# A change to a kernel

A Trainium2 kernel in raw Bass. Each change is traced through the code before it is run; then its result is given, and at the end why.

## The inputs

From the reference program:

~~~python
D_MODEL = 1024
BATCH = 1
SEQ = 512
DEPTH = 2
HEAD_DIM = 64
ROPE_DIMS = HEAD_DIM // 4
ROPE_THETA = 500000.0
Q_BLOCK = 128
CONV_W = 3
CONV_WIDTH = 512
DIFF_HEADS = 4
DIFF_V_DIM = 2 * HEAD_DIM
NSA_HEADS = 8
NSA_GROUPS = 2
NSA_HPG = NSA_HEADS // NSA_GROUPS
CMP_BLOCK = 32
CMP_STRIDE = 16
SEL_BLOCK = 64
SEL_TOPK = 16
N_LOCAL_SEL = 2
WINDOW = 512
PHI_HIDDEN = 128
BRANCH_WIDTH = 512
N_BRANCHES = 3
D_FF = 2816
ALPHA = (2 * DEPTH) ** 0.25
BETA = (8 * DEPTH) ** -0.25
LN_EPS = 1e-5
NEG = -1e30
BIG = 1e30
COL_SIZES = (CONV_WIDTH, CONV_WIDTH, CONV_WIDTH,
             DIFF_HEADS * 2 * HEAD_DIM, DIFF_HEADS * 2 * HEAD_DIM, DIFF_HEADS * DIFF_V_DIM,
             NSA_HEADS * HEAD_DIM, 6 * NSA_GROUPS * HEAD_DIM, N_BRANCHES * NSA_HEADS,
             N_BRANCHES * D_MODEL)
D_IN = sum(COL_SIZES)
SPLIT_POINTS = tuple(int(c) for c in np.cumsum(COL_SIZES)[:-1])
N_MIXERS = 2
N_A_LAYERS = (DEPTH + 1) // 2
N_B_LAYERS = DEPTH // 2
RMS_EPS = 1e-6
def setup_inputs(seed=0):
    out = dict(first_inputs(seed))
    for name, value in second_inputs(seed + 1).items():
        if name != "x":
            out[name + "_2"] = value
    return out
def setup_inputs(seed=0):
    import zlib
    import numpy as np
    out = dict(_drawn_inputs(seed))
    spreads = {}
    factors = {'diff_lambda': 2.957,
     'diff_subln': 6.569,
     'ffn_conv_b': 3.234,
     'a_gate_b_2': 8.0,
     'b_w1_2': 8.0,
     'b_w2_2': 8.0,
     'b_a0_2': 3.055,
     'b_a1_2': 3.023,
     'b_a2_2': 3.154,
     'b_gn_b_2': 8.0,
     'nsa_cmp_pos': 4.416,
     'a_conv_b_2': 3.256,
     'a_b_out_2': 3.48}
    for name, (base, spread) in spreads.items():
        noise = np.random.default_rng([zlib.crc32(name.encode()), seed]).standard_normal(out[name].shape)
        drawn = base * np.exp(spread * noise) if base else spread * noise
        out[name] = __import__('jax').numpy.asarray(drawn.astype(out[name].dtype))
    for name, factor in factors.items():
        out[name] = (out[name] * factor).astype(out[name].dtype)
    return out
~~~

## The kernel

This version passes the check below. Parts that the changes do not touch are left out, as marked.

~~~python
import concourse.bass as bass
from concourse import mybir
from concourse.alu_op_type import AluOpType as ALU
from contextlib import ExitStack
import math
import numpy as np
F32 = mybir.dt.float32
F32R = mybir.dt.float32r
ACT = mybir.ActivationFunctionType
AXX = mybir.AxisListType.X
P = 128
S = 512
D = 1024
KT = D // P
ST = S // P
DEPTH = 2
HD = 64
# ... lines 18 to 29 left out
RING = 4
CHUNK = 8 * P
# ... lines 32 to 73 left out
RC = S // P
QU = 4
CH = 64
NC = S // CH
RU = NC * KT // QU
U_WO = 3
SUB = 32
# ... lines 81 to 88 left out
C_TAIL = B_MFF + 2 * (C_HUP + C_HDN)
# ... lines 90 to 97 left out
B_R = B_V + KT
B_RWO = B_R + KT
B_TAIL1 = B_RWO + C_RWO
N_CHUNKS = B_TAIL1 + C_TAIL
SPLIT_RUNS = ((B_LRU, C_LRU_IN), (B_LRU_OUT, C_LRU_OUT + C_TAIL), (B_RWO, C_RWO + C_TAIL))
# ... lines 103 to 120 left out
for _name, _n in (("mask1", 2 * CH), ("mask2", 2 * CH), ("upper", SUB), ("lower", SUB), ("reset", S), ("ones", P), ("sel", NHR + 30)):
# ... lines 122 to 152 left out
def build(nc, a, out, stop=None):
    ctx = ExitStack()
    with ctx:
# ... lines 156 to 167 left out
        def over(name, first, n, dt=F32):
            return nc.alloc_sbuf_tensor_at(name, [P, n, S], dt, offset=arena_base + first * S * 4)[:]
        ring, RL = both("ring", [P, RING, CHUNK])
# ... lines 171 to 174 left out
        Z = over("Z", 16, 28)
        PROB, PT = Z[:, 0:8, :], Z[:, 8:12, :]
        Y, YL = over("Y", 44, 12), over("Y_lo", 44, 12, F32R)
# ... lines 178 to 190 left out
        RS = sb("RS", [P, S])
# ... lines 192 to 205 left out
        MEMT, CST2T, RELU = over("MEM", 64, 4), over("CST2", 68, 4), over("RELU", 68, 4)
# ... lines 207 to 210 left out
        SOLVE_TMP = nc.alloc_sbuf_tensor_at("SOLVE_TMP", [P, 2 * P], F32, offset=const_base)
        GSIG = sb("GSIG", [P, ST, 3, NH])
        CST = sb("CST", [P, NCST])
# ... lines 214 to 229 left out
        landed = [sem(f"landed{j}") for j in range(RING)]
        used = sem("used")
# ... lines 232 to 283 left out
        MID = CST[:, lane0:lane0 + 3 * KT * NC].rearrange("p (a n c) -> p a n c", a=3, n=KT)
        MN = MEMT.rearrange("p t n -> p (t n)").rearrange("p (k s) -> p k s", k=KT)
        CST2 = CST2T.rearrange("p t n -> p (t n)")
# ... lines 287 to 298 left out
        TURNING = [t.rearrange("p n s -> p (n s)").rearrange("p (l i c x) -> p l i c x", l=2, i=2, c=NC)
                   for t in (Y[:, 0:KT, :], Z[:, 8:16, :], Z[:, 16:24, :], YL[:, 0:KT, :])]
        BH, KH, VH, OUT_LOW = [[t[:, n // QU, n % 2, :, n % QU // 2 * CH:n % QU // 2 * CH + CH] for n in range(KT)] for t in TURNING]
        def by_chunk(x):
            return x.rearrange("p (c t) -> p c t", c=NC)
# ... lines 304 to 309 left out
        STAGE = Y[:, 11, :].rearrange("p (i c h t) -> p i c h t", i=2, c=RC, h=2)
        SOLVE = Z[:, 24:28, :].rearrange("p k s -> p (k s)").rearrange("p (i s t) -> p i s t", i=2, s=SUB)
        DIAG = [t.rearrange("p (e n t) -> p e n t", e=2, n=KT)[:, e]
                for t in (VSGF[:, 0:S], VSGF[:, S:2 * S], LEF[:, 0:S], LEF[:, S:2 * S]) for e in range(2)]
        BLOCKS = [Y[:, 8, i * QU * SUB:(i + 1) * QU * SUB].rearrange("p (q t) -> p q t", q=QU) for i in range(4)]
        ZI = CSF[:, 2 * QU * HD:2 * QU * HD + QU * SUB].rearrange("p (q t) -> p q t", q=QU)
        XT0 = CSF[:, 2 * QU * HD + QU * SUB:3 * QU * HD + QU * SUB]
        PU = RS[:].rearrange("p (a q i) -> p a q i", a=2, q=QU)
# ... lines 318 to 320 left out
        TMP = [RS[:], over("TMP", 72, 1)[:, 0, :]]
        LANES = []
        for L in range(2):
            if L == 0:
                g1, g2, bktok, vtok, xt = Y[:, 11, :], TMP[1], Y[:, 9, :], SOLVE_TMP[:, 0:QU * HD], XT0
            else:
                g1, g2, bktok, vtok, xt = Z[:, 24, :], Z[:, 25, :], Z[:, 26, :], Z[:, 27, 0:QU * HD], Z[:, 27, QU * HD:2 * QU * HD]
            LANES.append(dict(
                g1=g1.rearrange("p (q a t) -> p q a t", q=QU, a=2), g2=g2.rearrange("p (q a t) -> p q a t", q=QU, a=2),
                bktok=bktok.rearrange("p (a i e c) -> p a i e c", a=2, i=QU // 2, e=2),
                vtok=vtok.rearrange("p (i e c) -> p i e c", i=QU // 2, e=2), xt=xt.rearrange("p (q t) -> p q t", q=QU),
# ... lines 332 to 337 left out
        TOK_BK, TOK_V, KEY = twin(0, 0, 2 * P), ps[:, 0, 2 * P:4 * P], twin(0, 0, 2 * P)
        DECAY, BELOW, OFF = twin(2, 0, 2 * P), ps[:, 2, 3 * P:4 * P], ps[:, 2, 2 * P:3 * P]
        RIGHT, SOL, NEXT, OUTP = twin(4, 0, P), twin(4, P, 2 * P), twin(4, 2 * P, 3 * P), twin(6, 0, P)
# ... lines 341 to 347 left out
        def cst2(name, i=0, n=None):
            c, m = C2COL[name]
            return CST2[:, c + i:c + (m if n is None else i + n)]
# ... lines 351 to 376 left out
        lru_ea = sem("lru_ea")
        lru_m = sem("lru_m")
        scaled = sem("scaled")
        mq = sem("mq")
        mv = sem("mv")
        m_sc, m_max, m_exp, m_p, m_tr, m_pt, m_o = [sem(f"m_{k}") for k in ("sc", "max", "exp", "p", "tr", "pt", "o")]
        src_hi, src_lo = sem("src_hi"), sem("src_lo")
        mem_hi, mem_lo = sem("mem_hi"), sem("mem_lo")
        mup_r = sem("mup_r")
        mup = sem("mup")
        mix = sem("mix")
        rkv = sem("rkv")
        lora = sem("lora")
        lw = sem("lw")
        la = sem("la")
        kk = {k: sem(f"kk_{k}") for k in ("sum", "root", "cast", "done")}
        cum = sem("cum")
        rw = {k: sem(f"rw_{k}") for k in (
            "lora_a", "g2", "exp", "hat", "gram", "ext", "cut", "out0", "out1", "in", "solved", "back", "diag", "r", "prod", "bonus", "bv", "bias",
# ... lines 396 to 402 stand in the diff
        @block.sync
        def _(sp):
            for j in range(RING):
                sp.dma_start(ring[:, j, :], a["weights"][j]).then_inc(landed[j], 16)
                if j < 2:
                    for h in (2 * j, 2 * j + 1):
                        two = slice(2 * h, 2 * h + 2)
# ... lines 410 to 420 stand in the diff
                sp.dma_start(out[:, n:n + 2, :], X[:, n:n + 2, :]).then_inc(out_done, 16)
            sp.wait_ge(out_done, KT // 2 * 16)
        @block.tensor
        def _(pe):
            mm = nc.tensor.matmul
            def arrived(quad, j):
                pe.wait_ge(landed[j], quad * 16 + 16)
            def three(o, lh, ll, rh, rl, start, stop):
                mm(o, lh, rh, start=start, stop=False)
                mm(o, ll, rh, start=False, stop=False)
                return mm(o, lh, rl, start=False, stop=stop)
            def warm(bank, n, t=CST):
                for _ in range(n):
                    mm(ps[:, bank, :], cst("mean"), t[:, 0:S], start=True, stop=True)
            def tile(t, k):
                return t[k] if isinstance(t, list) else t[:, k, :]
            def w(j, k):
                return ring[:, j, k * P:k * P + P]
            def wh(j, k):
# ... lines 440 to 573 left out
            for l in range(DEPTH):
# ... lines 575 to 581 left out
                with pe.Fori(1, Z_DQ // RING) as i:
# ... lines 583 to 605 left out
                warm(7, 2)
# ... lines 607 to 693 left out
                warm(6, 2)
                spread(l, 0)
                warm(7, 2)
                first_quad(W0 + n_split(B_UP), 0, XH, XL, x1, l * KT, 1, (up_c, l * C_UP))
                with pe.Fori(1, C_UP // RING) as i:
# ... lines 699 to 721 left out
                warm(6, 2)
                spread(l, 1)
                warm(7, 2)
# ... lines 725 to 744 left out
            def gemm(first, tiles, hi, lo, free, base, src, bank=0, event=None, before=None, skewed=False, second=None, third=None, lanes=RING - 1, late=None):
# ... lines 746 to 768 left out
                if tiles > done * RING:
                    with pe.Fori(done, tiles // RING) as i:
# ... lines 771 to 773 left out
            def tail(l):
# ... lines 775 to 791 left out
                warm(0, 2)
# ... lines 793 to 827 left out
                warm(4, 2)
# ... lines 829 to 838 left out
                warm(1, 1)
                rms_spread(4 + 6 * l)
                warm(2, 3)
                for h in range(2):
                    U = B + B_MFF + h * (C_HUP + C_HDN)
                    gemm(U, C_HUP, AH, NL, mup_r, l * F2T + h * HALF, SRC[f"up{l}"] if h == 0 else None, 4, 5 + 6 * l if h == 0 else None)
                    with pe.Fori(0, 2) as i:
# ... lines 846 to 856 left out
                if l == 1:
                    warm(6, 3)
# ... lines 859 to 880 left out
            warm(3, 3)
# ... lines 882 to 907 left out
            def head_cast(bank, n):
                for b in range(ST):
                    for e in range(2):
                        own = b * 32 + 2 * n + e
                        ins = mm(ps[e * HD:e * HD + HD, bank, b * P:b * P + P], cst("ident")[:, own:own + 1].to_broadcast([P, HD]), ROWS,
# ... lines 913 to 928 left out
            for k in range(KT):
                ins = mm(ps[0:HD, 4, :], ring[:, 0, k * HD:k * HD + HD], MIX[1][k], start=(k == 0), stop=(k == KT - 1))
            ins.then_inc(lora, 1)
            pe.wait_ge(mix, 3 * KT)
            for k in range(KT):
                ins = mm(ps[HD:P, 5, :], ring[:, 0, 512 + k * HD:512 + k * HD + HD], MIX[0][k], start=(k == 0), stop=(k == KT - 1))
# ... lines 935 to 947 left out
            def lora_tiles(first, end):
                for n in range(first, end):
# ... lines 950 to 952 left out
                    mm(ps[:, 1 + n % 3, :], ring[0:HD, 2, n * P:n * P + P], TW, start=True, stop=True).then_inc(lora, 1)
                    ins = mm(ps[:, 4 + n % 3, :], ring[HD:P, 2, n * P:n * P + P], TA_, start=True, stop=True)
                    ins.then_inc(rw["lora_a"] if n < KT - 1 else used, 1)
            def value_tile(n, first=0, end=KT):
                c = B_V + n
                if first == 0:
                    pe.wait_ge(rkv, KT + n + 1)
                    arrived(c // RING, c % RING)
                for k in range(first, end):
                    ins = mm(ps[:, c % 4, :], w(c % RING, k), MIX[0][k], start=(k == 0), stop=(k == KT - 1))
                if end == KT:
                    ins.then_inc(used, 1)
                return ins
            lora_tiles(0, 3)
            pe.wait_ge(mix, 5 * KT)
            value_tile(0, 0, 3)
            lora_tiles(3, 5)
            value_tile(0, 3, 5)
            lora_tiles(5, KT)
            pe.wait_ge(rw["g2"], 1)
            value_tile(0, 5, 6).then_inc(used, 1)
            value_tile(0, 6)
            pe.wait_ge(lw, KT)
            pe.wait_ge(la, 3 + KT)
            pe.wait_ge(kk["root"], 2)
            def kk_cast(n):
                if n >= 2:
                    pe.wait_ge(kk["done"], n - 1)
                head_cast(4 + n % 2, n).then_inc(kk["cast"], 1)
            def diagonal_grams(n):
                pe.wait_ge(rw["hat"], n + 1)
                if n >= 1:
                    pe.wait_ge(rw["ext"], n)
                for c in range(NC):
                    own, t = slice(c % 2 * HD, c % 2 * HD + HD), slice(c * CH, c * CH + CH)
                    for h in range(2):
                        rows = slice(h * HD, h * HD + HD)
                        ins = mm(ps[own, 6 + h, t], BH[n][rows, c, :], AR[rows, 1, n, t], start=True, stop=True)
                ins.then_inc(rw["gram"], 1)
            kk_cast(0)
            kk_cast(1)
            value_tile(1)
            kk_cast(2)
# ... lines 996 to 1010 stand in the diff
            kk_cast(7)
            value_tile(5, 4)
            value_tile(6, 0, 4)
            diagonal_grams(5)
            value_tile(6, 4)
            diagonal_grams(6)
            value_tile(7)
            diagonal_grams(7)
            pe.wait_ge(mix, 6 * KT)
            def bonus(n):
                pe.wait_ge(rw["prod"], n + 1)
                if n >= 2:
                    pe.wait_ge(rw["bv"], n - 1)
                mm(ps[:, 4 + n % 2, :], cst2("ones"), TMP[n % 2], start=True, stop=True).then_inc(rw["bonus"], 1)
            for n in range(KT):
                c = B_R + n
                if n < RING:
                    pe.wait_ge(rkv, 2 * KT + n + 1)
                else:
                    pe.wait_ge(rw["r"], n - RING + 1)
                arrived(c // RING, c % RING)
                for k in range(KT):
                    ins = mm(ps[:, c % 4, :], w(c % RING, k), MIX[1][k], start=(k == 0), stop=(k == KT - 1))
# ... lines 1034 to 1043 stand in the diff
            def heads(first=0, end=QU // 2):
                for i in range(first, end):
                    for e, b in ((0, 0), (1, 1), (1, 0), (0, 1)):
                        yield i, e, b, slice(e * HD, e * HD + HD), slice(b * HD, b * HD + HD)
            def turn_tokens(u):
                B, n0, t, c = unit(u)
                for i in range(QU // 2):
                    x = slice(i * P, i * P + P)
                    for src, dst in zip(TURNING, (TOK_BK[:, 0, x], TOK_BK[:, 1, x], TOK_V[:, x])):
                        ins = nc.tensor.transpose(dst, src[:, u % 2, i, c, :], cst("ident"))
                ins.then_inc(rw["tr"], 1)
            def grams(src, u, dst):
                B, n0, t, c = unit(u)
                for i, e, b, rows, own in heads():
                    n = n0 + 2 * b + i
                    ins = mm(dst[own, e, i * 2 * CH:i * 2 * CH + 2 * CH].rearrange("p (a t) -> p a t", a=2), src[n][rows, c, :],
                             AR[rows, :, n, t], start=True, stop=True)
                return ins
            def decay_grams(u):
                if u >= 3:
                    pe.wait_ge(rw["out"], u - 2)
                grams(BH, u, DECAY).then_inc(rw["g1"], 1)
            def key_grams(u):
                pe.wait_ge(rw["tok"], u + 1)
                grams(KH, u, KEY).then_inc(rw["g2g"], 1)
            def blocks_below(u):
                B, n0, t, c = unit(u)
                pe.wait_ge(rw["g1m"], u + 1)
# ... lines 1072 to 1078 stand in the diff
                B, n0, t, c = unit(u)
                pe.wait_ge(rw["xd"], u + 1)
                pe.wait_ge(rw["zc"], u + 1)
                for q in range(QU):
                    for b in (0, HD):
                        ins = mm(OFF[b:b + SUB, q * SUB:q * SUB + SUB], ZI[b + SUB:b + HD, q, :],
                                 B["xd"][b + SUB:b + HD, q, :], start=True, stop=True)
                ins.then_inc(rw["xt1"], 1)
            def key_parts(u):
                B, n0, t, c = unit(u)
                pe.wait_ge(rw["g2m"], u + 1)
                pe.wait_ge(rw["yc"], u)
                for a, dst in ((1, RIGHT), (0, OUTP)):
                    for i, e, b, rows, own in heads():
                        ins = mm(dst[own, e, i * HD:i * HD + HD], B["g2"][own, 2 * e + i, a, :], B["vtok"][own, i, e, :],
                                 start=(i == 0), stop=False)
                ins.then_inc(rw["kp"], 1)
            def state_parts(u):
                B, n0, t, c = unit(u)
                pe.wait_ge(rw["kp"], u + 1)
                if c >= 1:
                    pe.wait_ge(rw["sh"], u - 1)
                for i, e, b, rows, own in heads():
                    mm(RIGHT[own, e, i * HD:i * HD + HD], AR[rows, 1, n0 + 2 * b + i, t], B["sh"][rows, 2 * b + i, :], start=False,
                       stop=(i == QU // 2 - 1))
                for i, e, b, rows, own in heads():
                    ins = mm(OUTP[own, e, i * HD:i * HD + HD], AR[rows, 0, n0 + 2 * b + i, t], B["sh"][rows, 2 * b + i, :],
                             start=False, stop=False)
                ins.then_inc(rw["p"], 1)
            def solution(u):
                B, n0, t, c = unit(u)
                pe.wait_ge(rw["xt1c"], u + 1)
# ... lines 1111 to 1117 stand in the diff
                pe.wait_ge(rw["utc"], u + 1)
                for i, e, b, rows, own in heads():
                    ins = mm(OUTP[own, e, i * HD:i * HD + HD], B["g1"][own, 2 * e + i, 0, :], PU[own, 1, 2 * e + i, :], start=False,
                             stop=(i == QU // 2 - 1))
                ins.then_inc(rw["y"], 1)
                if c < NC - 1:
                    for pair in (0, 1):
                        for i, e, b, rows, own in heads(pair, pair + 1):
                            mm(NEXT[rows, b, i * HD:i * HD + HD], B["bktok"][own, 0, i, e, :], PU[own, 1, 2 * e + i, :], start=True, stop=False)
                        for i, e, b, rows, own in heads(pair, pair + 1):
                            ins = mm(NEXT[rows, b, i * HD:i * HD + HD], B["bktok"][own, 1, i, e, :], B["vtok"][own, i, e, :], start=False, stop=True)
                    ins.then_inc(rw["s"], 1)
            def turn_output(u):
                pe.wait_ge(rw["yn"], u + 1)
                TURNED = turned_at(u)[0]
                for i in range(QU // 2):
                    ins = nc.tensor.transpose(TURNED[:, i::QU // 2, :], YTOK[u % 2][:, 2 * i:2 * i + 2, :].rearrange("p e x -> p (e x)"), cst("ident"))
                ins.then_inc(rw["yt"], 1)
            def gate(u):
                B, n0, t, c = unit(u)
                GATED = turned_at(u)[1]
                if u >= 1:
# ... lines 1140 to 1152 stand in the diff
                state_parts(u)
                if after:
                    turn_tokens(u + 1)
                solution(u)
                if after:
                    decay_grams(u + 1)
                outputs(u)
                if after:
                    blocks_below(u + 1)
                    key_grams(u + 1)
                    inverse(u + 1)
                if u >= 1:
                    gate(u - 1)
                    turn_output(u - 1)
                if after:
                    key_parts(u + 1)
            pe.wait_ge(rw["yc"], RU - 1)
            warm(0, 2)
            def last_turned():
                gate(RU - 1)
                turn_output(RU - 1)
                warm(6, 2)
            gemm(B_RWO, C_RWO, AH, OUT_LOW, t_ready, 32, SRC["rwo"], before=(QU, last_turned), skewed=True,
# ... lines 1176 to 1179 left out
        def _(act):
            av = nc.scalar.activation
            def round_chunk(quad, j):
                act.wait_ge(landed[j], quad * 16 + 16)
                av(RH[:, j, :], ring[:, j, :], ACT.Copy).then_inc(w_hi, 1)
            def ahead(quad, j, end=None):
                if end is None or quad * RING + j + 3 < end:
# ... lines 1187 to 1241 left out
            for l in range(DEPTH):
# ... lines 1243 to 1265 left out
                with act.Fori(1, Z_DQ // RING) as i:
                    for j in range(RING):
                        act.wait_ge(used, C + i * RING + (j + 1))
                        ahead(Q + i, j)
                        av(Z[:, bass.ds(i * RING + j, 1), :], ps[:, j:j + 1, :], ACT.Copy).then_inc(zc, 1)
# ... lines 1271 to 1386 left out
                def up(i, first):
                    for e in range(2):
                        act.wait_ge(up_h, l * FT + i * 2 + (e + 1))
                        for v in range(2):
# ... lines 1391 to 1395 left out
                            av(T1[:, j, :], ps[:, j, :], ACT.Identity, bias=PAR[:, bass.ds(f + PCOL["up_b"][0], 1)],
                               scale=PAR[:, bass.ds(f + (PCOL["up_w"][0] + 2 * 2 * FT), 1)]).then_inc(up_a, 1)
# ... lines 1398 to 1400 left out
                with act.Fori(1, C_UP // RING) as i:
# ... lines 1402 to 1419 left out
            def split_in(residual, gain, first=0, end=KT + 1):
                for n in range(first, end):
# ... lines 1422 to 1446 left out
            def copies(first, tiles, dst, at, done, func=ACT.Copy, cols=S, bias=None, bank=0, split=True, end=None):
                def quad(i):
                    for j in range(RING):
                        act.wait_ge(used, i * RING + (first + j + 1))
                        if split:
                            ahead(i + first // RING, j, end)
                        kw = {} if bias is None else {"bias": PAR2[:, bass.ds(i * RING + (bias + j), 1)]}
                        av(dst[:, bass.ds(i * RING + (at + j), 1), :], ps[:, bank + j:bank + j + 1, 0:cols], func, **kw).then_inc(done, 1)
                with act.Fori(0, tiles // RING - (end is not None)) as i:
                    quad(i)
                if end is not None:
# ... lines 1458 to 1462 left out
            def tail(l):
# ... lines 1464 to 1522 left out
                for h in range(2):
                    U = B + B_MFF + h * (C_HUP + C_HDN)
                    def up_squares(i, *tiles):
                        for j in tiles:
                            act.wait_ge(mup_r, i * RING + (4 + l * F2T + h * HALF + j + 1))
                            t = bass.ds(i * RING + j, 1) if h else slice(i * RING + j, i * RING + j + 1)
# ... lines 1529 to 1539 left out
                    else:
                        with act.Fori(0, C_HUP // RING) as i:
# ... lines 1542 to 1630 left out
            act.dma_start(CST2[:, 0:NCST2], a["cst2"]).then_inc(cst2_in, 16)
# ... lines 1632 to 1643 left out
            act.wait_ge(landed[3], B_LORA // RING * 16 + 16)
            av(G2W, ring[:, 3, :], ACT.Copy).then_inc(rw["g2"], 1)
# ... lines 1646 to 1665 left out
                av(MID[:, 0, n, :], MID[:, 0, n, :], ACT.Exp, scale=K0)
                av(MID[:, 1:3, n, :], MID[:, 1:3, n, :], ACT.Exp, scale=-K0)
                av(VH[n], by_chunk(N[:, n, :]), ACT.Exp, scale=K0)
                av(N[:, n, :], N[:, n, :], ACT.Exp, scale=-K0)
                if n >= 2:
                    act.wait_ge(rw["hat"], n - 1)
                av(by_chunk(Y[:, 8 + n % 2, :]), BH[n], ACT.Identity, scale=par2("k_a", n, 1), bias=GB[:, n:n + 1]).then_inc(rw["exp"], 1)
            def values(n):
                act.wait_ge(used, B_V + n + 1)
                act.wait_ge(rw["hat"], n + 1)
                av(VH[n], by_chunk(ps[:, (B_V + n) % 4, :]), ACT.Copy).then_inc(rkv, 1)
            def diagonal(n):
                act.wait_ge(rw["gram"], n + 1)
                if n >= 2:
                    act.wait_ge(rw[f"out{n % 2}"], n // 2 * 16)
                for h in range(2):
                    for b in range(P // SUB):
                        rows = slice(b * SUB, b * SUB + SUB)
                        ins = av(STAGE[rows, n % 2, :, h, :], ps[rows, 6 + h, :].rearrange("p (c t) -> p c t", c=RC)[:, :, rows], ACT.Copy)
# ... lines 1685 to 1691 stand in the diff
                for j in range(2):
# ... lines 1693 to 1699 stand in the diff
                values(n)
                if n + 4 < KT:
                    exps(n + 4)
                diagonal(n)
                if n == 3:
                    solve_in(0)
            act.wait_ge(rw["in"], RC * 16)
            solve_in(1)
            def solved(i):
# ... lines 1709 to 1732 stand in the diff
            def tokens_copied(u):
                B, n0, t = unit(u)
                act.wait_ge(rw["tr"], u + 1)
                av(B["bktok"].rearrange("p a i e c -> p a (i e c)"), TOK_BK, ACT.Copy)
                av(B["vtok"].rearrange("p i e c -> p (i e c)"), TOK_V, ACT.Copy).then_inc(rw["tok"], 1)
            def below_copied(u):
                B, n0, t = unit(u)
                act.wait_ge(rw["z"], u + 1)
                av(ZI.rearrange("p q j -> p (q j)"), BELOW, ACT.Copy).then_inc(rw["zc"], 1)
            def inverse_copied(u):
                B, n0, t = unit(u)
                act.wait_ge(rw["xt1"], u + 1)
                x = OFF.rearrange("p (q j) -> p q j", q=QU)
                for b in (0, HD):
                    ins = av(B["xt"][b:b + SUB, :, SUB:HD], x[b:b + SUB], ACT.Copy)
                ins.then_inc(rw["xt1c"], 1)
            def right_copied(u):
                B, n0, t = unit(u)
                act.wait_ge(rw["p"], u + 1)
                av(PU[:, 0].rearrange("p (b q) i -> p b (q i)", b=2), RIGHT, ACT.Copy).then_inc(rw["pt"], 1)
            def solution_copied(u):
                B, n0, t = unit(u)
                act.wait_ge(rw["ut"], u + 1)
                av(PU[:, 1].rearrange("p (b q) i -> p b (q i)", b=2), SOL, ACT.Copy).then_inc(rw["utc"], 1)
            def output_copied(u):
                B, n0, t = unit(u)
                act.wait_ge(rw["y"], u + 1)
                av(YTOK[u % 2].rearrange("p (i e) x -> p e i x", e=2), OUTP.rearrange("p e (i x) -> p e i x", i=2), ACT.Copy).then_inc(rw["yc"], 1)
            def output_squared(u):
                act.wait_ge(rw["center"], u + 1)
                av(YSQ, YTOK[u % 2], ACT.Square).then_inc(rw["sq"], 1)
            def output_root(u):
                act.wait_ge(rw["var"], u + 1)
                av(GN3, GN2, ACT.Sqrt, bias=par2("gn_eps"), scale=1.0 / HD).then_inc(rw["root"], 1)
            def output_high(u):
                B, n0, t = unit(u)
                act.wait_ge(rw["out"], u + 1)
                ins = av(four_heads(AH[:, n0:n0 + QU, t]), out_of(0, u % 2, u // 2), ACT.Copy)
                if u < 2 * (NC - 1):
                    ins.then_inc(rw["hi"], 1)
                else:
                    ins.then_inc(src_hi, QU)
# ... lines 1775 to 1780 stand in the diff
                if u >= 1:
                    output_squared(u - 1)
                solution_copied(u)
                if u >= 1:
                    output_root(u - 1)
                if after:
                    tokens_copied(u + 1)
                if u in (1, 2):
                    bias(2 * u + 2)
                    bias(2 * u + 3)
                if U_WO <= u < U_WO + RING - 1:
                    round_chunk(B_RWO // RING, u - U_WO)
                output_copied(u)
                if after:
                    below_copied(u + 1)
                if u >= 2:
                    output_high(u - 2)
                if after:
                    inverse_copied(u + 1)
# ... lines 1800 to 1803 left out
            last_slot(B_RWO // RING)
            act.dma_start(MK, D3).then_inc(keys_moved, 16)
            av(MNH, MN, ACT.Copy).then_inc(mem_hi, 1)
            out_tiles(B_RWO, 8, gain(1, 1))
# ... lines 1808 to 1810 left out
        def _(dve):
# ... lines 1812 to 1939 left out
            for l in range(DEPTH):
# ... lines 1941 to 2098 left out
                with dve.Fori(0, C_UP // RING) as i:
                    for e in range(2):
                        for b in range(2):
# ... lines 2102 to 2104 left out
                            for k in (1, 0):
                                y = T1[:, j, 2 - k:S]
                                ins = stt(y, ps[:, j, 0:S - 2 + k], PAR[:, bass.ds(f + (PCOL["up_w"][0] + k * 2 * FT), 1)], y, ALU.mult, ALU.add)
# ... lines 2108 to 2112 left out
                        t = bass.ds(i * 2 + e, 1)
# ... lines 2114 to 2169 left out
            def remainders(lo, whole, base, first=0, end=KT):
                for n in range(first, end):
# ... lines 2172 to 2175 left out
            def tail(l):
# ... lines 2177 to 2205 left out
                for h in range(2):
                    U = B + B_MFF + h * (C_HUP + C_HDN)
                    def up(i, bank):
                        for j in range(RING):
                            dve.wait_ge(used, i * RING + (U + j + 1))
                            stt(RELU[:, j, :], ps[:, bank + j, :], 0.0, RS[:], ALU.max, ALU.mult).then_inc(mup_r, 1)
                            t = bass.ds(i * RING + j, 1) if h else slice(i * RING + j, i * RING + j + 1)
# ... lines 2213 to 2217 left out
                    else:
                        with dve.Fori(0, C_HUP // RING) as i:
# ... lines 2220 to 2352 left out
            def decay(n):
# ... lines 2354 to 2357 left out
                t4 = t.rearrange("p (c t) -> p c t", c=NC)
                v.tensor_copy(MID[:, 0:2, n, :], t4[:, :, CH // 2 - 1].unsqueeze(1).to_broadcast([P, 2, NC]))
                tt(MID[:, 2, n, :], t4[:, :, CH - 1], t4[:, :, CH // 2 - 1], ALU.subtract)
                tt(N[:, n, :].rearrange("p (c t) -> p c t", c=NC), t4, t4[:, :, CH // 2 - 1:CH // 2].to_broadcast([P, NC, CH]),
# ... lines 2362 to 2368 left out
            for n in range(KT):
# ... lines 2370 to 2380 left out
                a4, e4 = [x.rearrange("p (c t) -> p c t", c=NC) for x in (a, N[:, n, :])]
                stt(a4[:, :, 1:CH], a4[:, :, 1:CH], -1.0, e4[:, :, 0:CH - 1], ALU.mult, ALU.mult)
                stt(a4[:, :, 0], a4[:, :, 0], -1.0, MID[:, 0, n, :], ALU.mult, ALU.mult)
                tt(b, b, VH[n], ALU.mult).then_inc(rw["hat"], 1)
            def r_hat(n):
# ... lines 2386 to 2388 left out
                if n >= 2:
                    dve.wait_ge(rw["bonus"], n - 1)
                stt(by_chunk(TMP[n % 2]), by_chunk(AR[:, 0, n, :]), par2("r_k", n, 1), KH[n], ALU.mult, ALU.mult).then_inc(rw["prod"], 1)
            def bonus_value(n):
                dve.wait_ge(rkv, 4 + KT + n + 1)
                dve.wait_ge(rw["bonus"], n + 1)
                tt(by_chunk(N[:, n, :]), VH[n], by_chunk(ps[:, 4 + n % 2, :]), ALU.mult).then_inc(rw["bv"], 1)
            def solve(i, first, end):
                m = SOLVE[:, i]
                for s in range(first, end):
                    if s == 0:
                        v.memset(m.rearrange("p s t -> p (s t)")[:, ::SUB + 1], 1.0)
                        dve.drain()
                    rows, cols = SUB - 1 - s, s + 1
                    t = SOLVE_TMP[:, 0:rows * cols].rearrange("p (t r) -> p t r", t=rows)
                    tt(t, m[:, s, s + 1:SUB].unsqueeze(2).to_broadcast([P, rows, cols]),
                       m[:, s, 0:cols].unsqueeze(1).to_broadcast([P, rows, cols]), ALU.mult)
                    dve.drain()
                    ins = tt(m[:, s + 1:SUB, 0:cols], m[:, s + 1:SUB, 0:cols], t, ALU.add)
                    if s == SUB - 2:
                        ins.then_inc(rw["solved"], 1)
                    else:
                        dve.drain()
            dve.wait_ge(rw["in"], RC * 16)
            solve(0, 0, SUB - 1)
            for n in range(KT):
                r_hat(n)
                if n >= 2:
                    bonus_value(n - 2)
# ... lines 2418 to 2425 stand in the diff
            def masked(u, src, ready, mask, dst, done):
                B, n0, t, c = unit(u)
                dve.wait_ge(rw[ready], u + 1)
                m = cst2(mask).unsqueeze(1).to_broadcast([P, QU, 2 * CH]).rearrange("p (b q) x -> p b q x", b=2)
                tt(B[dst].rearrange("p (b q) a t -> p b q (a t)", b=2), src.rearrange("p b (q x) -> p b q x", q=2), m, ALU.mult).then_inc(rw[done], 1)
            def blocks_turned(u):
                B, n0, t, c = unit(u)
                dve.wait_ge(rw["x0"], u + 1)
                if u >= 2:
                    dve.wait_ge(rw["xt1"], u - 1)
                    dve.wait_ge(rw["xtd"], u - 1)
                v.transpose(B["xd"].rearrange("p q t -> p (q t)"), B["x0"].rearrange("p q t -> p (q t)")).then_inc(rw["xd"], 1)
            def per_head(t):
                return t.unsqueeze(2).to_broadcast([P, QU, HD])
            def centered(u):
                y = YTOK[u % 2]
                dve.wait_ge(rw["yc"], u + 1)
                v.tensor_reduce(GN1, y, AXX, ALU.add)
                dve.drain()
# ... lines 2445 to 2454 left out
            def gated(u):
# ... lines 2456 to 2460 left out
                tt(out, y, four_heads(par2("gn_g", n0, QU).unsqueeze(2).to_broadcast([P, QU, CH])), ALU.mult)
                dve.drain()
                tt(out, out, four_heads(N[:, n0:n0 + QU, t]), ALU.add)
                dve.drain()
                tt(out, out, g, ALU.mult).then_inc(rw["out"], 1)
            def output_low(u):
                B, n0, t, c = unit(u)
                if c < NC - 1:
                    dve.wait_ge(rw["hi"], u + 1)
                else:
                    dve.wait_ge(src_hi, HI0 + SRC["rwo"] + n0 + QU)
                ins = tt(out_of(3, u % 2, c), out_of(0, u % 2, c), four_heads(XHF[:, n0:n0 + QU, t]), ALU.subtract)
                if c == NC - 1:
                    ins.then_inc(src_lo, QU)
            def state(u):
                B, n0, t, c = unit(u)
                dve.wait_ge(rw["s"], u + 1)
                st = STATE[:, n0:n0 + QU, :]
                tt(st.rearrange("p (b q) i -> p b q i", b=2), NEXT.rearrange("p b (q i) -> p b q i", q=2),
# ... lines 2480 to 2489 stand in the diff
                if u >= 2:
                    gated(u - 2)
                if u >= 1:
                    variance(u - 1)
                if u + 2 < RU:
                    blocks_turned(u + 2)
                if after:
                    if u == 0:
                        dve.wait_ge(rw["back"], 32)
                    masked(u + 1, DECAY, "g1", "mask1", "g1", "g1m")
                if u >= 1:
                    normed(u - 1)
                if u < 2 * (NC - 1):
                    state(u)
                if after:
                    masked(u + 1, KEY, "g2g", "mask2", "g2", "g2m")
                if u >= 2:
                    output_low(u - 2)
                if after:
                    centered(u)
                if U_WO <= u < U_WO + RING - 1:
                    dve.wait_ge(w_hi, n_split(B_RWO) + u - U_WO + 1)
                    tt(RL[:, u - U_WO, :], ring[:, u - U_WO, :], RH[:, u - U_WO, :].bitcast(F32), ALU.subtract).then_inc(w_lo, 1)
# ... lines 2513 to 2523 left out
        def _(pool):
            def remainder(split, j):
                pool.wait_ge(w_hi, split + 1)
                nc.gpsimd.tensor_tensor(RL[:, j, :], ring[:, j, :], RH[:, j, :].bitcast(F32), ALU.subtract).then_inc(w_lo, 1)
            def remainders(split, quads):
                with pool.Fori(0, quads) as i:
# ... lines 2530 to 2540 left out
            for n in range(KT):
                pool.wait_ge(rw["ext"], n + 1)
                d = STAGE[:, n % 2].rearrange("p c h t -> p (c h) t")
                nc.gpsimd.tensor_tensor(d, d, cst2("upper").unsqueeze(1).to_broadcast([P, 2 * RC, SUB]), ALU.mult).then_inc(rw["cut"], 1)
# ... lines 2545 to 2547 left out
            for u in range(RU):
                B, c, n0 = LANES[u % 2], u // 2, QU * (u % 2)
                if u < 2:
                    pool.wait_ge(rw["diag"], 2 * NC * 16 * (u + 1))
# ... lines 2552 to 2554 left out
                nc.gpsimd.tensor_tensor(B["x0"], DIAG[c][:, n0:n0 + QU, :], cst2("lower").unsqueeze(1).to_broadcast([P, QU, SUB]),
                                        ALU.mult).then_inc(rw["x0"], 1)
                pool.wait_ge(rw["xd"], u + 1)
                if u < 2:
                    if u == 0:
                        pool.wait_ge(rw["r"], KT)
                    for b in (0, HD):
                        nc.gpsimd.memset(B["xt"][b + SUB:b + HD, :, 0:SUB], 0.0)
# ... lines 2563 to 2565 left out
                for b in range(P // SUB):
                    rows, at = slice(b * SUB, b * SUB + SUB), b % 2 * SUB
                    ins = nc.gpsimd.tensor_copy(B["xt"][rows, :, at:at + SUB], B["xd"][rows])
# ... lines 2569 to 2634 left out
        first, second = rows(kv[:, D:])
# ... lines 2636 to 2657 left out
def second_constants():
# ... lines 2659 to 2661 left out
    b, t = np.arange(SUB)[None], np.arange(CH)[None]
    part = {
        "mask1": np.concatenate([r % CH <= t, np.ones((P, CH))], axis=1), "mask2": np.concatenate([r % CH <= t, r % CH < t], axis=1),
        "upper": r % SUB < b, "lower": r % SUB >= b, "reset": np.tile((np.arange(S) % CH != 0)[None], (P, 1)),
# ... lines 2666 to 2689 left out
def kernel(**inputs):
# ... lines 2691 to 2694 left out
    arrays = {
        "x": i["x"][0].T.reshape(KT, P, S).transpose(1, 0, 2),
        "weights": np.concatenate([first_weights(i, l) for l in range(DEPTH)] + [second_weights(i)]),
# ... lines 2698 to 2702 left out
    aps = {k: nc.dram_tensor(f"in_{k}", v.shape, F32, kind="ExternalInput").ap() for k, v in arrays.items()}
    out = nc.dram_tensor("out_x", (P, KT, S), F32, kind="ExternalOutput").ap()
# ... lines 2705 to 2707 left out
~~~

## The check

Each version is built for the chip and then run in the instruction-level simulator with its race detector on. The run must end, and the outputs must be finite and agree with the reference within bounds. A version can fail by a data race, a semaphore race, a deadlock, NaN or inf, wrong values, a read of memory that it has not written, or a refusal by the build. The simulator fills memory that was never written with NaN and refuses most reads of bytes that still belong to an earlier tile.

## Change 1, to the kernel above

~~~diff
--- before.py
+++ after.py
@@ -396,7 +396,7 @@
             "tr", "tok", "g1", "g1m", "x0", "xd", "xtd", "g2g", "g2m", "z", "zc", "xt1", "xt1c", "sh", "p", "pt", "ut", "utc",
             "kp",
             "y", "yc", "center", "sq", "var", "root", "yn", "yt", "out", "hi", "s")}
-        D1 = nc.dram_tensor("diag_in", (2, QU // 2, RC, 2, 2, P, SUB), F32).ap()
+        D1 = nc.dram_tensor("diag_in", (2, RC, 2, QU // 2, 2, P, SUB), F32).ap()
         D2 = nc.dram_tensor("diag_out", (2, RC, KT // 2, 2, P, SUB), F32).ap()
         D3 = nc.dram_tensor("mem_keys", (P, KT, S2), F32).ap()
         block = ctx.enter_context(nc.Block())
@@ -410,11 +410,20 @@
                         sp.dma_start(X[:, two, :], a["x"][:, two, :]).then_inc(x_in[h], 16)
             sp.dma_start(CST[:], a["cst"]).then_inc(cst_in, 16)
             sp.dma_start(PAR2[:], a["par2"]).then_inc(par2_in, 16)
-            with sp.Fori(1, N_CHUNKS // RING) as q:
-                for j in range(RING):
-                    sp.wait_ge(used, q * RING + (j + 1 - RING))
-                    sp.dma_start(ring[:, j, :], a["weights"][bass.ds(q * RING + j, 1)]
-                                 .rearrange("a p c -> (a p) c")).then_inc(landed[j], 16)
+            def quads(first, end):
+                with sp.Fori(first, end) as q:
+                    for j in range(RING):
+                        sp.wait_ge(used, q * RING + (j + 1 - RING))
+                        sp.dma_start(ring[:, j, :], a["weights"][bass.ds(q * RING + j, 1)]
+                                     .rearrange("a p c -> (a p) c")).then_inc(landed[j], 16)
+            quads(1, B_RWO // RING)
+            sp.wait_ge(rw["diag"], 2 * NC * 16)
+            sp.wait_ge(rw["back"], 32)
+            for c in range(NC):
+                for h in range(2):
+                    sp.dma_start(DIAG[c][h * HD:h * HD + HD, QU:2 * QU, :],
+                                 D2[1, c // 2, :, h, c % 2 * CH:c % 2 * CH + CH].rearrange("n p t -> p n t")).then_inc(rw["diag"], 16)
+            quads(B_RWO // RING, N_CHUNKS // RING)
             for n in range(0, KT, 2):
                 sp.wait_ge(xr2, 6 * KT + n // 2 + 1)
                 sp.wait_ge(in_add, len(IN_AT) + n // 2 + 1)
@@ -996,15 +1005,15 @@
             diagonal_grams(0)
             kk_cast(3)
             value_tile(2)
+            value_tile(3, 0, 4)
             diagonal_grams(1)
             kk_cast(4)
-            value_tile(3, 0, 4)
+            value_tile(3, 4)
+            value_tile(4, 0, 4)
             diagonal_grams(2)
-            value_tile(3, 4)
             kk_cast(5)
-            value_tile(4, 0, 4)
+            value_tile(4, 4)
             diagonal_grams(3)
-            value_tile(4, 4)
             kk_cast(6)
             value_tile(5, 0, 4)
             diagonal_grams(4)
@@ -1034,10 +1043,6 @@
                 ins.then_inc(used, 1)
                 if n >= 2:
                     bonus(n - 2)
-            bonus(KT - 2)
-            bonus(KT - 1)
-            pe.wait_ge(rw["bv"], KT)
-            pe.wait_ge(rw["ext"], KT)
             def unit(u):
                 c, L = u // 2, u % 2
                 return LANES[L], QU * L, slice(c * CH, c * CH + CH), c
@@ -1072,7 +1077,7 @@
                 pe.wait_ge(rw["x0"], u + 1)
                 for q in range(QU):
                     for b in (0, HD):
-                        ins = mm(BELOW[b + SUB:b + HD, q * SUB:q * SUB + SUB], B["g1"][b:b + SUB, 2 * (q % 2) + q // 2, 1, SUB:HD],
+                        ins = mm(BELOW[b + SUB:b + HD, q * SUB:q * SUB + SUB], B["g1"][b:b + SUB, q, 1, SUB:HD],
                                  B["x0"][b:b + SUB, q, :], start=True, stop=True)
                 ins.then_inc(rw["z"], 1)
             def inverse(u):
@@ -1111,7 +1116,7 @@
                 pe.wait_ge(rw["xtd"], u + 1)
                 pe.wait_ge(rw["pt"], u + 1)
                 for i, e, b, rows, own in heads():
-                    ins = mm(SOL[own, e, i * HD:i * HD + HD], B["xt"][own, 2 * i + e, :], PU[own, 0, 2 * e + i, :], start=True, stop=True)
+                    ins = mm(SOL[own, e, i * HD:i * HD + HD], B["xt"][own, 2 * e + i, :], PU[own, 0, 2 * e + i, :], start=True, stop=True)
                 ins.then_inc(rw["ut"], 1)
             def outputs(u):
                 B, n0, t, c = unit(u)
@@ -1140,13 +1145,17 @@
                     pe.wait_ge(rw["out"], u)
                 for q in range(QU):
                     mm(GATED[:, q, :], G2W[:, (n0 + q) * P:(n0 + q) * P + P], TG[:, t], start=True, stop=True)
+            pe.wait_ge(rw["r"], 6)
+            turn_tokens(0)
+            bonus(KT - 2)
             pe.wait_ge(rw["r"], KT)
-            turn_tokens(0)
             decay_grams(0)
-            warm(7, 2, CST2)
+            bonus(KT - 1)
             blocks_below(0)
             key_grams(0)
             inverse(0)
+            pe.wait_ge(rw["bv"], KT)
+            pe.wait_ge(rw["ext"], KT)
             key_parts(0)
             for u in range(RU):
                 after = u + 1 < RU
@@ -1685,7 +1694,7 @@
                 ins.then_inc(rw["ext"], 1)
                 act.wait_ge(rw["cut"], n + 1)
                 g, b, i = n // QU, n % QU // 2, n % 2
-                act.dma_start(D1[g, i, :, :, b].rearrange("c e p t -> p (c e) t"), STAGE[:, n % 2].rearrange("p c e t -> p (c e) t")).then_inc(rw[f"out{n % 2}"], 16)
+                act.dma_start(D1[g, :, :, i, b].rearrange("c e p t -> p (c e) t"), STAGE[:, n % 2].rearrange("p c e t -> p (c e) t")).then_inc(rw[f"out{n % 2}"], 16)
             act.wait_ge(la, 3 + KT)
             act.wait_ge(keys_moved, 16)
             def solve_in(i):
@@ -1693,7 +1702,7 @@
                     act.wait_ge(rw[f"out{j}"], (i + 1) * KT // 4 * 16)
                 for c in range(RC):
                     act.dma_start(SOLVE[c * P // RC:(c + 1) * P // RC, i].rearrange("p s t -> p (s t)"),
-                                  D1[i, :, c].rearrange("i e b (k s) t -> i (e b k) (s t)", k=P // SUB)).then_inc(rw["in"], 16)
+                                  D1[i, c].rearrange("e i b (k s) t -> (e i b k) (s t)", k=P // SUB)).then_inc(rw["in"], 16)
             for n in range(4):
                 exps(n)
             for n in range(KT):
@@ -1709,24 +1718,21 @@
                 act.wait_ge(rw["solved"], i + 1)
                 act.dma_start(D2[i].rearrange("c n h (b s) t -> (c n h b) (s t)", b=P // SUB),
                               SOLVE[:, i].rearrange("p s t -> p (s t)")).then_inc(rw["back"], 16)
-            def diagonals(i):
-                act.wait_ge(rw["back"], 16 * i + 16)
-                if i:
-                    act.wait_ge(rw["diag"], 2 * NC * 16)
+            def diagonals():
+                act.wait_ge(rw["back"], 16)
                 for c in range(NC):
                     for h in range(2):
-                        act.dma_start(DIAG[c][h * HD:h * HD + HD, QU * i:QU * i + QU, :],
-                                      D2[i, c // 2, :, h, c % 2 * CH:c % 2 * CH + CH].rearrange("n p t -> p n t")).then_inc(rw["diag"], 16)
+                        act.dma_start(DIAG[c][h * HD:h * HD + HD, 0:QU, :],
+                                      D2[0, c // 2, :, h, c % 2 * CH:c % 2 * CH + CH].rearrange("n p t -> p n t")).then_inc(rw["diag"], 16)
             def bias(n):
                 act.wait_ge(rw["bv"], n + 1)
                 av(N[:, n, :], N[:, n, :], ACT.Identity, bias=par2("gn_b", n, 1)).then_inc(rw["bias"], 1)
             solved(0)
-            diagonals(0)
+            diagonals()
             av(JUNK[:], par2("rms_eps"), ACT.Sqrt)
             for n in range(4):
                 bias(n)
             solved(1)
-            diagonals(1)
             def unit(u):
                 c, L = u // 2, u % 2
                 return LANES[L], QU * L, slice(c * CH, c * CH + CH)
@@ -1775,6 +1781,7 @@
             tokens_copied(0)
             below_copied(0)
             inverse_copied(0)
+            act.wait_ge(rw["back"], 32)
             for u in range(RU):
                 after = u + 1 < RU
                 right_copied(u)
@@ -2418,8 +2425,6 @@
                 if n == 0:
                     dve.wait_ge(rw["in"], 2 * RC * 16)
                 solve(1, 6 * n, min(6 * n + 6, SUB - 1))
-            bonus_value(KT - 2)
-            bonus_value(KT - 1)
             def unit(u):
                 c, L = u // 2, u % 2
                 return LANES[L], QU * L, slice(c * CH, c * CH + CH), c
@@ -2480,10 +2485,12 @@
                    B["sh"].rearrange("p (b q) i -> p b q i", b=2), ALU.add)
                 dve.drain()
                 tt(B["sh"], st, MID[:, 2, n0:n0 + QU, c:c + 1].to_broadcast([P, QU, HD]), ALU.mult).then_inc(rw["sh"], 1)
+            blocks_turned(0)
+            masked(0, DECAY, "g1", "mask1", "g1", "g1m")
+            bonus_value(KT - 2)
+            bonus_value(KT - 1)
+            masked(0, KEY, "g2g", "mask2", "g2", "g2m")
             tt(MID[:, 2, :, 0:NC - 1], MID[:, 2, :, 0:NC - 1], MID[:, 1, :, 1:NC], ALU.mult)
-            masked(0, DECAY, "g1", "mask1", "g1", "g1m")
-            blocks_turned(0)
-            masked(0, KEY, "g2g", "mask2", "g2", "g2m")
             blocks_turned(1)
             for u in range(RU):
                 after = u + 1 < RU
~~~

### Trace

1. Hunks in order.
- D1's shape becomes (group, c, e, i, b, P, SUB).
- `sp` splits its weight loop at `B_RWO // RING` and issues the 16 group-1 `DIAG` loads, on `rw["diag"]` and `rw["back"]`.
- PE reorders `value_tile(3)` and `value_tile(4)` around `diagonal_grams` (banks 3 and 0).
- PE drops the two last `bonus` calls and two waits after the R loop.
- `blocks_below` and `solution` change their head index.
- The PE prologue is reordered, `turn_tokens(0)` waits only for `r` >= 6, and `warm(7, 2, CST2)` goes.
- `act` writes and reads D1 in the new order, loads only group 0 of `DIAG`, and waits for `back` 32 before its loop.
- DVE moves `bonus_value(6)`, `bonus_value(7)`, `blocks_turned(0)` and the MID product.

2. D1 layout. `diagonal` has n = 4g + 2b + i and writes `D1[g, :, :, i, b]`, dims (c, e, P, SUB). In the new shape the e stride is 4·P·SUB and the c stride 8·P·SUB, so `(c e)` still merges. `D1[i, c]` has dims (e, i, b, P, SUB), and `(e i b k)` = 2·2·2·4 = 32 partitions, equal to `P // RC`. The D2 write reads those partitions as `(c n h b)`, so n = 2e + i and h = b.

3. Do all users of the per-head index follow? `DIAG[c][h*HD...]` puts b in the partition half and 2e + i in the index. Pool copies that slice into `x0`, and `xd`, `ZI`, `OFF` and `xt` keep q throughout. `grams` writes bank e, columns by i, and `masked` views g1 as (b q) = 2e + i. So `B["g1"][b:b + SUB, q, 1, SUB:HD]` pairs with `B["x0"][..., q, :]`. In `solution`, `xt` at 2e + i meets `PU` at 2e + i. For e=1, i=0 both give 2, where the older indexing used 1 for `xt`. Consistent.

4. Can `diag` be counted by two queues? `act` posts 16 DMAs × 16 = 256. `sp` issues its own only after `sp.wait_ge(rw["diag"], 2 * NC * 16)`, when every act increment has landed. Pool's 256 can then be met only by act's, and 512 needs all. The waits are full counts, as the Trainium skill's DMA page demands. For D2, `back` >= 32 is both solution writes landed; `act` waits for `back` 16 before issuing `solved(1)`, so that wait is unambiguous too.

5. Are the `DIAG` bytes of group 1 free when `sp` writes them? The second `back` DMA is issued by `act` after `solved(1)`, the same program point that used to precede `diagonals(1)`. `sp` observes that DMA's completion, so it inherits the ordering. Group 1 writes `QU:2*QU`, disjoint from group 0.

6. Could `sp` block weights that its wait needs? `quads(1, B_RWO // RING)` ends with R chunks 4..7, waiting on `used` of R chunks 0..3. `back` 32 needs `solved` 2, reached in DVE's R loop at n = 5 (steps 30..30), which needs only R chunks already queued ahead. The RWO quad is first consumed at u = 3. The B_RWO split is quad-aligned: `value_tile(0)` interleaves with lora banks 1..3, which fits bank 0 for B_V, and RWO is addressed as quad plus j from 0. No cycle here.

7. Lane 1 buffers lie on SOLVE (Z 24..27). The removed `diagonals(1)` carried act's `back` 32 wait. `tokens_copied(1)` writes Z 26 and 27 inside the loop at u = 0, after the new `act.wait_ge(rw["back"], 32)`. DVE's g1 write at Z 24 keeps its own wait, and pool's `xt` write follows `diag` 512. `tokens_copied(0)` writes SOLVE_TMP after `solved` 2. That closes the removed wait.

8. Value reorder. `value_tile(3, 0, 4)` waits `rkv` 12. `bonus_value` waits `4 + KT + n + 1` for `values(n)`, so `values(0)` gives 13 and count 12 precedes any value tile. `value_tile(4, 0, 4)` needs 13: `values(0)` comes after `exps(3)`, which needs `hat` 2. `hat` 0 and 1 rest on `kk_cast(0)` and `kk_cast(1)`, already issued; `values(0)` also needs chunk 0 used, also earlier. Bank 0 is then free. The accumulation is interrupted only by banks 4..7, and `used` still rises in chunk order. The producer of count 12 is left out; nothing printed ties it to `diagonal_grams(1)`.

9. Is `r` >= 6 enough for `turn_tokens(0)`? It writes banks 0 and 1. R tiles 4 and 5 lie there, and `r_hat(4)` and `r_hat(5)` are counts 5 and 6; tiles 6 and 7 occupy banks 2 and 3. The R loop itself reuses banks by this count. Its sources are BH, KH and VH of n = 0..3, covered by `hat` 8 and by `rkv` 2·KT + 4. `decay_grams(0)` writes banks 2 and 3 after `r` >= KT.

10. Bonus moves. `bonus(6)` needs `prod` 7 and `bv` 5; `bonus(7)` needs `prod` 8 and `bv` 6; DVE's loop at n = 7 ends with `bonus_value(5)`, so both can start. Lane 0's g2 is `TMP[1]`, which `bonus(7)` reads: is it overwritten early? `masked(0, KEY, ...)` stands after `bonus_value(7)`, which waits for `bonus` 8. Closed. RS (`TMP[0]`) becomes PU only after `p` 1. `key_parts(0)` writes banks 4..7 after `bv` 8 and `ext` 8, so DVE's and act's readers are finished.

11. The prologue as a chain: pool `x0` (diag 256) → DVE `xd`; PE `g1` → `g1m` → `blocks_below` → `z`, `zc` → `inverse`; act `tok` → `key_grams`; DVE `bonus_value` → `g2m` → `key_parts`. `tokens_copied(0)` precedes `below_copied(0)` on act, matching PE. `blocks_turned(1)` needs `x0` 2, then `diag` 512 from `sp`, which rests on DVE only through counts that DVE has given by then. No cycle. BELOW and OFF share bank 2 with DECAY, but `g1m` and `zc` separate the readers.

12. Removed `warm` wrote scratch in bank 7; `key_parts` starts its groups there with `start=(i == 0)`, so it needs no earlier bits. g1 in lane 0 overlays STAGE; DVE has waited `in` 2·RC·16, behind the STAGE stores. MID's product still precedes `state(0)`, which drains before reading MID.

13. Weighing: no fault found. The riskiest new access is `masked(0, KEY)` over `TMP[1]`, closed by `dve.wait_ge(rw["bonus"], n + 1)` in `bonus_value(7)`; next is the `sp` load of `DIAG`, closed by `back` 32. Some residue lies in the left-out `r_hat` and `rkv` lines. The version is expected to pass.

Verdict before the run: it passes the check (chance of passing: 86 in 100).

### Result

The version passed the check. It also gave the right result on a Trainium2 chip.

## Why change 1 passed

A near version failed with a data race:

~~~text
RaceCondition: Single-core race (core 0)
WRITE(Z_54) without proper synchronization with prior op READ(Z_54) that updates rw_back to 32, but this WRITE only waited on rw_back >= 16. The prior op is SDMA packets on HWDGE queue of Activation (qActDynamicHW) engines 0,1,2,3,4,5,6,7,8,9,10,11,12,13,14,15 (#74 on engine 0).
Prior Instruction I-18537 : ACT DMACopy wait:S[rw_solved]>=2 out=[dt.float32@diag_out_set+131072:[[1024, 128], [1, 1024]]] in=[dt.float32@Z_54_set+13312:[[14336, 128], [1, 1024]]] queue=qActDynamicHW mode=Copy oob_is_err=True cce_op=AluOpType.bypass single_packet=False ant_dge_precooked=True  update:S[rw_back]+=16
[cut]
~~~

From that version to this one:

~~~diff
--- before.py
+++ after.py
@@ -1782,4 +1782,5 @@
             below_copied(0)
             inverse_copied(0)
+            act.wait_ge(rw["back"], 32)
             for u in range(RU):
                 after = u + 1 < RU
~~~

The easiest break is act's own wait on the second solution store. Before the change `diagonals(1)` made act wait for `back` 32. With that call moved to `sp`, act's last printed wait on `back` is `act.wait_ge(rw["back"], 16)` in `diagonals()`, before `solved(1)` issues its DMA. That DMA reads `SOLVE[:, 1]`, which is `Z[:, 26:28]`.

The near version lacks only `act.wait_ge(rw["back"], 32)`. Its message shows the read at `Z_54_set+13312`; 26 × 512 = 13312, so it is tile 26 onwards. The racing write "only waited on rw_back >= 16". The printed part of the message does not name it; likely it is `tokens_copied(1)` at u = 0, which writes lane 1's `bktok` (Z 26) and `vtok` (Z 27).

Nothing else printed orders that write: `tr` 2 follows `state_parts(0)`, which needs no count from the store. DVE's `back` 32 wait comes later, before `masked(1, DECAY, ...)`, and pool's lane 1 `x0` waits for `diag` 512, which `sp` raises after `back` 32.

The rule behind the message: a write is safe once it follows, by its engine's own wait or through another engine's, the full count of the DMA that reads its bytes. The Trainium skill's DMA page agrees that only the full count marks completion. The added wait restores it.

The trace in hindsight. Step 7 decided it: it names act's lost `back` 32 wait, the writes to Z 26 and 27 at u = 0 and the new line that closes them.



Step 13 puts `TMP[1]` and the `DIAG` load ahead of Z 26; the near version's run shows that Z 26 was the place one line from failing.

Step 8 left the producer of `rkv` 12 open and step 13 leaned on left-out `r_hat` and `rkv` lines; the simulator pass shows no stall there. Step 6 inferred the alignment of `B_RWO` from bank use, as the constants are left out; the right result fits it.

To carry over. When a DMA load moves from one queue to another, list the semaphore waits that left the old engine with it, and check that engine's later writes against every DMA that still reads those bytes.
